# A change to a kernel

A Trainium2 kernel in Tile. Each change is traced through the code before it is run; then its result is given, and at the end why.

## The inputs

From the reference program:

~~~python
D_MODEL = 2048
BATCH = 1
SEQ = 256
DEPTH = 1
DEC_BATCH = 8
DEC_SEQ = 1
PAST_LEN = 2048
PAGE_SIZE = 128
D_MIX = D_MODEL
D_A = D_MIX // 2
D_B = D_MIX - D_A
H_A = 4
DK = D_A // H_A
DV = D_A // H_A
G_B = 8
CONV_W = 3
D_FF = 5504
CHUNK = 64
GATE_CAP = 15.0
EPS = 1e-6
D_IN_TOT = 4 * D_A + 2 * H_A + 3 * D_B
kernel_name = "hymba_mlstm_shortconv_macaron_step"
_drawn_inputs = setup_inputs
def setup_inputs(seed: int = 0) -> dict:
    key = jax.random.key(seed)
    ks = iter(jax.random.split(key, 32))
    f32 = jnp.float32
    def nrm(shape, scale):
        return jax.random.normal(next(ks), shape, f32) * scale
    def gain(shape):
        return 1.0 + nrm(shape, 0.05)
    b_in = jax.random.normal(next(ks), (DEPTH, H_A), f32) * 0.1
    b_fg = 3.0 + jax.random.normal(next(ks), (DEPTH, H_A), f32) * 0.1
    return {
        "x_prompt": nrm((BATCH, SEQ, D_MODEL), 1.0),
        "x_sample": nrm((DEC_BATCH, DEC_SEQ, D_MODEL), 1.0),
        "state_mlstm_C": nrm((DEPTH, DEC_BATCH, H_A, DK, DV), 0.1),
        "state_mlstm_n": nrm((DEPTH, DEC_BATCH, H_A, DK), 0.1),
        "state_mlstm_m": nrm((DEPTH, DEC_BATCH, H_A), 1.0),
        "state_conv": nrm((DEPTH, DEC_BATCH, CONV_W - 1, D_B), 1.0),
        "norm_ffn1": gain((DEPTH, D_MODEL)),
        "ffn1_gate": nrm((DEPTH, D_MODEL, D_FF), D_MODEL ** -0.5),
        "ffn1_up": nrm((DEPTH, D_MODEL, D_FF), D_MODEL ** -0.5),
        "ffn1_down": nrm((DEPTH, D_FF, D_MODEL), D_FF ** -0.5),
        "norm_mix": gain((DEPTH, D_MODEL)),
        "w_in": nrm((DEPTH, D_MODEL, D_IN_TOT), D_MODEL ** -0.5),
        "b_gates": jnp.concatenate([b_in, b_fg], axis=-1),
        "conv_w": nrm((DEPTH, CONV_W, D_B), CONV_W ** -0.5),
        "conv_b": nrm((DEPTH, D_B), 0.02),
        "norm_mlstm": gain((DEPTH, D_A)),
        "norm_conv": gain((DEPTH, D_B)),
        "w_out": nrm((DEPTH, D_MIX, D_MODEL), D_MIX ** -0.5),
        "norm_ffn2": gain((DEPTH, D_MODEL)),
        "ffn2_gate": nrm((DEPTH, D_MODEL, D_FF), D_MODEL ** -0.5),
        "ffn2_up": nrm((DEPTH, D_MODEL, D_FF), D_MODEL ** -0.5),
        "ffn2_down": nrm((DEPTH, D_FF, D_MODEL), D_FF ** -0.5),
        "norm_final": gain((D_MODEL,)),
    }
def setup_inputs(seed=0):
    import zlib
    import numpy as np
    out = dict(_drawn_inputs(seed))
    spreads = {}
    factors = {'conv_b': 4.82, 'norm_mlstm': 3.775, 'norm_ffn2': 3.65}
    for name, (base, spread) in spreads.items():
        noise = np.random.default_rng([zlib.crc32(name.encode()), seed]).standard_normal(out[name].shape)
        drawn = base * np.exp(spread * noise) if base else spread * noise
        out[name] = __import__('jax').numpy.asarray(drawn.astype(out[name].dtype))
    for name, factor in factors.items():
        out[name] = (out[name] * factor).astype(out[name].dtype)
    return out
~~~

## The kernel

This version passes the check below.

~~~python
from contextlib import ExitStack
import concourse.bass as bass
import concourse.tile as tile
from concourse import mybir
from concourse.masks import make_identity
from concourse._compat import with_exitstack
F32 = mybir.dt.float32
F32R = mybir.dt.float32r
AF = mybir.ActivationFunctionType
ALU = mybir.AluOpType
D = 2048
KB = D // 128
SEQ = 256
NS = 8
T = SEQ + NS
DFF = 5504
NFB = DFF // 128
HALVES = (range(0, 22), range(22, NFB))
DA = 1024
NH = 4
HD = 256
EPS = 1e-6
CAP = 15.0
RS = {n: (2.0 * n) ** (-1.0 / 3.0) for n in (D, HD, 128)}
WK = 8
AHEAD = 3
FIRST = [(0, 1), (1, 1)] + [(k, 2) for k in range(2, KB, 2)]
V_N1, V_MIX, V_N2, V_FIN = 0, 16, 32, 48
V_ML, V_NC, V_CB, V_CW = 64, 72, 80, 88
NV = 112
Q, K, V, O, GB, GC, XC = (8 * i for i in range(7))
def head_blocks(hd):
    return [p + 2 * hd + i for p in (Q, K, V) for i in range(2)]
def conv_blocks(cb):
    return [GC + cb, XC + cb, GB + cb]
MIX_ORDER = "h0 c0 h1 c1 h2 c2 h3 c3 c4 c5 c6 c7 o0 o1 o2 o3 o4 o5 o6 o7".split()
def mix_blocks(item):
    n = int(item[1])
    return {"h": head_blocks, "c": conv_blocks, "o": lambda ob: [O + ob]}[item[0]](n)
def weight_plan(a):
    plan = []
    def add(key, src, n, m=128):
        parts = -(-n // WK)
        cut = [n * i // parts for i in range(parts + 1)]
        for k0, k1 in zip(cut, cut[1:]):
            plan.append((key, src[:, k0:k1, :], k1 - k0, m, False))
    def ffn(layer, first):
        gu, d = a[f"w{layer}gu"], a[f"w{layer}d"]
        for half, blocks in enumerate(HALVES):
            for j in blocks:
                if j >= first:
                    add((layer, "g", j), gu[j, 0], KB)
                    add((layer, "u", j), gu[j, 1], KB)
            for db in range(KB):
                b0, b1 = blocks[0], blocks[-1] + 1
                add((layer, "d", half, db), d[db][:, b0:b1, :], b1 - b0)
    four = a["w1gu"][0:2].rearrange("j g p k m -> p (j g) k m")
    for k0, n in FIRST:
        plan.append(("four", four[:, :, k0 : k0 + n, :], 4 * n, 128, True))
    ffn("1", 2)
    add("gates", a["wg"], KB, 64)
    for item in MIX_ORDER:
        for b in mix_blocks(item):
            add(("in", b), a["win"][b], KB)
    for db in range(KB):
        add(("out", db), a["wout"][db], KB)
    ffn("2", 0)
    return plan
@with_exitstack
def hymba_step(ctx: ExitStack, tc: tile.TileContext, a: dict):
    nc = tc.nc
    PSUM = bass.MemoryType.PSUM
    const = ctx.enter_context(tc.tile_pool(name="const", bufs=1))
    hpool = ctx.enter_context(tc.tile_pool(name="hpool", bufs=1))
    xpool = ctx.enter_context(tc.tile_pool(name="xpool", bufs=1))
    wpool = ctx.enter_context(tc.tile_pool(name="wpool", bufs=3))
    tmp = ctx.enter_context(tc.tile_pool(name="tmp", bufs=2))
    psum = ctx.enter_context(tc.tile_pool(name="psum", bufs=4, space=PSUM))
    vecs = const.tile([128, NV], F32, name="vecs")
    h = []
    hpair = []
    for kb in range(0, KB, 2):
        t = hpool.tile([128, 2, T], F32, name=f"h{kb}", tag=f"h{kb}")
        hpair.append(t)
        h += [t[:, 0, :], t[:, 1, :]]
    bg = const.tile([64, 1], F32, name="bg")
    nc.gpsimd.dma_start(bg, a["bg"])
    ctx.enter_context(tc.manual_schedule())
    nc.sync.dma_start(vecs, a["vecs"])
    warm = const.tile([128, 1], F32, name="warm")
    nc.vector.memset(warm, 0.0)
    nc.scalar.copy(warm, warm)
    ones = const.tile([128, 128], F32, name="ones")
    nc.vector.memset(ones, 1.0)
    zeros = const.tile([128, SEQ], F32, name="zeros")
    nc.vector.memset(zeros, 0.0)
    eps = {}
    for n, s in RS.items():
        eps[n] = const.tile([128, 1], F32, name=f"eps{n}")
        nc.vector.memset(eps[n], EPS / (s * s))
    ident = const.tile([128, 128], F32, name="ident")
    make_identity(nc, ident)
    plan = weight_plan(a)
    ready = []
    def fetch():
        if not plan:
            return
        key, src, n, m, four = plan.pop(0)
        raw = wpool.tile([128, WK, 128], F32, tag="wraw", name="wraw", bufs=4)[:, :n, :m]
        dst = raw.rearrange("p (f k) m -> p f k m", f=4) if four else raw
        nc.sync.dma_start(dst, src)
        hi = wpool.tile([128, WK, 128], F32R, tag="whi", name="whi", bufs=AHEAD + 1)
        nc.scalar.copy(hi[:, :n, :m], raw)
        lo = wpool.tile([128, WK, 128], F32R, tag="wlo", name="wlo", bufs=AHEAD + 1)
        nc.vector.tensor_tensor(
            lo[:, :n, :m], raw, hi[:, :n, :m].bitcast(F32), op=ALU.subtract
        )
        ready.append((key, hi, lo, n))
    seq, agenda = [0], {}
    def at(delta, fn, *args):
        agenda.setdefault(int(seq[0]) + delta, []).append((fn, args))
    def tick(step=None):
        if step is None:
            seq[0] = int(seq[0]) + 1
        else:
            seq[0] += step
        for fn, args in agenda.pop(seq[0], []):
            fn(*args)
    def bank():
        return psum.tile([128, 512], F32, tag="ps", name="ps", bufs=8)
    def three(ps, wh, wl, xk, first, last):
        nc.tensor.matmul(ps, wh, xk[:, 0, :], start=first, stop=False)
        nc.tensor.matmul(ps, wh, xk[:, 1, :], start=False, stop=False)
        nc.tensor.matmul(ps, wl, xk[:, 0, :], start=False, stop=last)
    def product(key, x, order, m=128):
        tick()
        ps = bank()[:m, :T]
        k, half = 0, 0.5
        while k < len(order):
            while plan and len(ready) < AHEAD:
                fetch()
            got, hi, lo, n = ready.pop(0)
            assert got == key, (got, key)
            for i in range(n):
                three(
                    ps, hi[:, i, :m], lo[:, i, :m], x[order[k]], k == 0, k == len(order) - 1
                )
                k += 1
            fetch()
            tick(half)
            half = 0
        return ps
    def products4(x, ahead):
        ps = [bank()[:, :T] for _ in range(4)]
        ahead(FIRST[0])
        fetch()
        for g, (k0, n) in enumerate(FIRST):
            if g + 1 < len(FIRST):
                ahead(FIRST[g + 1])
                fetch()
            else:
                while len(ready) < AHEAD + 1:
                    fetch()
            _, hi, lo, _ = ready.pop(0)
            for k in range(n):
                for j in range(4):
                    three(
                        ps[j], hi[:, n * j + k, :], lo[:, n * j + k, :], x[k0 + k],
                        k0 + k == 0, k0 + k == KB - 1,
                    )
        return ps
    def t264(tag, bufs=2, p=128):
        return tmp.tile([p, T], F32, tag=tag, name=tag, bufs=bufs)
    def split(dst, src, gain=None):
        if gain is None:
            nc.scalar.copy(dst[:, 0, :], src)
            nc.vector.tensor_tensor(
                dst[:, 1, :], src, dst[:, 0, :].bitcast(F32), op=ALU.subtract
            )
        else:
            nc.scalar.activation(dst[:, 0, :], src, AF.Copy, scale=gain)
            nc.vector.scalar_tensor_tensor(
                dst[:, 1, :], src, gain, dst[:, 0, :].bitcast(F32),
                op0=ALU.mult, op1=ALU.subtract,
            )
    def rsqrt(out, ssum, n):
        s = RS[n]
        y = t264("rs_y", 1)
        w = ssum.shape[-1]
        nc.scalar.activation(
            y[:, :w], ssum, AF.Abs_reciprocal_sqrt, bias=eps[n], scale=1.0 / (n * s * s)
        )
        q = t264("rs_q", 1)
        nc.vector.scalar_tensor_tensor(
            q[:, :w], y[:, :w], -1.0, y[:, :w], op0=ALU.mult, op1=ALU.mult
        )
        nc.vector.scalar_tensor_tensor(
            q[:, :w], ssum, n * EPS, q[:, :w], op0=ALU.add, op1=ALU.mult
        )
        nc.vector.scalar_tensor_tensor(
            out, q[:, :w], 3.0 * n * s * s, y[:, :w], op0=ALU.add, op1=ALU.mult
        )
    def column_sums(*src):
        ps = bank()[:, : src[0].shape[-1]]
        for i, s in enumerate(src):
            nc.tensor.matmul(ps, ones, s, start=(i == 0), stop=(i == len(src) - 1))
        return ps
    class Norm:
        def __init__(self, tag, col):
            self.tag, self.col, self.x, self.acc = tag, col, [None] * KB, None
        def block(self, kb, by_dve=False):
            self.cut(kb)
            self.square(kb, by_dve)
        def cut(self, kb):
            x = xpool.tile([128, 2, T], F32R, tag=f"x{kb}", name=f"x{self.tag}{kb}")
            split(x, h[kb], vecs[:, self.col + kb : self.col + kb + 1])
            self.x[kb] = x
            return x
        def square(self, kb, by_dve=False):
            eng = nc.vector if by_dve else nc.gpsimd
            if self.acc is None:
                self.acc = t264("acc", 1)
                eng.tensor_tensor(self.acc, h[kb], h[kb], op=ALU.mult)
            else:
                sq = t264("sq")
                eng.tensor_tensor(sq, h[kb], h[kb], op=ALU.mult)
                nc.gpsimd.tensor_tensor(self.acc, self.acc, sq, op=ALU.add)
        def finish(self, *rest):
            self.r = t264("rstd", 1)
            rsqrt(self.r, column_sums(self.acc, *rest), D)
    def ffn(layer, norm, done, start=None):
        with tc.tile_pool(name=f"act_{norm.tag}", bufs=1) as apool:
            first = True
            for half, blocks in enumerate(HALVES):
                act = {}
                for i, j in enumerate(blocks):
                    if start is not None and j < 2:
                        if j == 0:
                            ps4 = start()
                        pg, pu = ps4[2 * j : 2 * j + 2]
                    else:
                        pg = product((layer, "g", j), norm.x, range(KB))
                        pu = None
                    if first:
                        norm.finish()
                        first = False
                    zg = t264("ta")
                    nc.vector.tensor_tensor(zg, pg, norm.r, op=ALU.mult)
                    sg = t264("tb")
                    nc.scalar.activation(sg, zg, AF.Silu)
                    if pu is None:
                        pu = product((layer, "u", j), norm.x, range(KB))
                    zu = t264("tc")
                    nc.vector.tensor_tensor(zu, pu, norm.r, op=ALU.mult)
                    nc.vector.tensor_tensor(zu, zu, sg, op=ALU.mult)
                    t = apool.tile([128, 2, T], F32R, tag=f"a{i}", name=f"a{i}")
                    split(t, zu)
                    act[j] = t
                for db in range(KB):
                    ps = product((layer, "d", half, db), act, list(blocks))
                    nc.vector.scalar_tensor_tensor(
                        h[db], ps, 0.5, h[db], op0=ALU.mult, op1=ALU.add
                    )
                    if half == 1:
                        done(db)
    n1 = Norm("1", V_N1)
    def ahead(part):
        k0, n = part
        nc.sync.dma_start(
            hpair[k0 // 2][:, k0 % 2 : k0 % 2 + n, :], a["xt"][:, k0 : k0 + n, :]
        )
        for kb in range(k0, k0 + n):
            n1.block(kb, kb % 2 == 0)
    nm = Norm("m", V_MIX)
    ffn("1", n1, nm.block, lambda: products4(n1.x, ahead))
    n2 = Norm("2", V_N2)
    mix(tc, a, nm, n2, h, dict(
        const=const, tmp=tmp, psum=psum, ident=ident, ones=ones, zeros=zeros, vecs=vecs, bg=bg,
        product=product, split=split, rsqrt=rsqrt, column_sums=column_sums, t264=t264,
        bank=bank, at=at, tick=tick,
    ))
    nf = Norm("f", V_FIN)
    def done(kb):
        gain = vecs[:, V_FIN + kb : V_FIN + kb + 1]
        if kb < KB - 1:
            nf.square(kb)
            nc.scalar.activation(h[kb], h[kb], AF.Copy, scale=gain)
        else:
            sq = t264("sq")
            nc.vector.tensor_tensor(sq, h[kb], h[kb], op=ALU.mult)
            nf.finish(sq)
            nc.scalar.activation(h[kb], h[kb], AF.Copy, scale=gain)
    ffn("2", n2, done)
    for kb in range(KB):
        nc.vector.tensor_tensor(h[kb], h[kb], nf.r, op=ALU.mult)
        if kb < 2:
            nc.sync.dma_start(a["yt"][:, kb, :], h[kb])
        elif kb % 2:
            nc.sync.dma_start(a["yt"][:, kb - 1 : kb + 1, :], hpair[kb // 2])
def mix(tc, a, nm, n2, h, e):
    nc = tc.nc
    const, tmp, psum, vecs, zeros, ones = (
        e["const"], e["tmp"], e["psum"], e["vecs"], e["zeros"], e["ones"])
    ident, bg = e["ident"], e["bg"]
    product, split, rsqrt, column_sums, t264 = (
        e["product"], e["split"], e["rsqrt"], e["column_sums"], e["t264"])
    bank, at, tick = e["bank"], e["at"], e["tick"]
    all_k = range(KB)
    def project(b, out=None, tag="ta"):
        ps = product(("in", b), nm.x, all_k)
        z = out if out is not None else t264(tag)
        nc.vector.tensor_tensor(z, ps, nm.r, op=ALU.mult)
        return z
    outer = ExitStack()
    keep = outer.enter_context(tc.tile_pool(name="keep", bufs=1))
    x3 = [None] * 16
    for cb in range(8):
        x3[8 + cb] = keep.tile([128, 2, T], F32R, tag=f"yb{cb}", name=f"yb{cb}")
    ha = [keep.tile([128, 2, T], F32, tag=f"ha{i}", name=f"ha{i}") for i in range(NH)]
    inner = ExitStack()
    mp = inner.enter_context(tc.tile_pool(name="mixp", bufs=1))
    psg = product("gates", nm.x, all_k, m=64)
    nm.finish()
    zg = t264("ta", p=64)
    nc.vector.tensor_tensor(zg, psg, nm.r[:64], op=ALU.mult)
    bg15 = const.tile([64, 1], F32, name="bg15")
    nc.vector.tensor_scalar_mul(bg15, bg, 1.0 / CAP)
    gl = mp.tile([64, T], F32, name="gl")
    la, lb, lc = (t264(tag, p=64) for tag in ("tb", "tc", "yc"))
    f = slice(32, 64)
    rows = mp.tile([8, 2 * HD + 2], F32, tag="r", name="rows")
    rows = rows[:4, : 2 * SEQ].rearrange("p (j t) -> p j t", j=2)
    drows = tc.dram_tile([4, 2, SEQ], F32, name="drows")
    icol = mp.tile([128, 2, 4], F32, name="icol")
    sm = mp.tile([8, 6, 4], F32, name="sm")
    mi, ms, si, wi, em, rd = (sm[:, i, :] for i in range(6))
    m0 = mp.tile([8, 4], F32, name="m0")
    nc.gpsimd.dma_start(m0, a["m0"])
    buf = mp.tile([128, 8, NS, 2], F32, name="buf")
    nc.gpsimd.dma_start(buf, a["conv0"])
    cvp = mp.tile([128, 8, 2], F32, name="cvp")
    cvs = mp.tile([128, 8, NS, 2], F32, name="cvs")
    def gates_cap():
        nc.scalar.activation(zg, zg, AF.Tanh, bias=bg15, scale=1.0 / CAP)
        nc.vector.tensor_scalar_mul(gl, zg, CAP)
        nc.scalar.activation(la[f], gl[f], AF.Abs)
        nc.scalar.activation(la[f], la[f], AF.Exp, scale=-1.0)
    def gates_log():
        nc.vector.tensor_scalar_add(lb[f], la[f], 2.0)
        nc.vector.reciprocal(lb[f], lb[f])
        nc.vector.tensor_tensor(la[f], la[f], lb[f], op=ALU.mult)
        nc.vector.tensor_tensor(lb[f], la[f], la[f], op=ALU.mult)
        nc.vector.tensor_scalar_mul(lc[f], lb[f], 1.0 / 15.0)
    def gates_series():
        for n in (13, 11, 9, 7, 5, 3):
            nc.vector.scalar_tensor_tensor(
                lc[f], lc[f], 1.0 / n, lb[f], op0=ALU.add, op1=ALU.mult
            )
    def gates_rows():
        nc.vector.scalar_tensor_tensor(lc[f], lc[f], 1.0, la[f], op0=ALU.add, op1=ALU.mult)
        nc.vector.tensor_scalar_min(lb[f], gl[f], 0.0)
        nc.vector.scalar_tensor_tensor(gl[f], lc[f], -2.0, lb[f], op0=ALU.mult, op1=ALU.add)
        nc.vector.tensor_copy(rows[:, 0, :], gl[32:36, :SEQ])
        nc.vector.tensor_tensor_scan(
            rows[:, 1, :], rows[:, 0, :], gl[0:4, :SEQ], 0.0, op0=ALU.add, op1=ALU.max
        )
        nc.gpsimd.dma_start(drows, rows)
        nc.gpsimd.dma_start(a["m_p"], rows[:, 1, SEQ - 1 : SEQ])
    def gates_by_token():
        pst = bank()
        for sb in range(2):
            nc.tensor.transpose(
                pst[:, 64 * sb : 64 * sb + 64], gl[:, 128 * sb : 128 * sb + 128], ident[:64, :64]
            )
        nc.tensor.transpose(pst[:8, 128:192], gl[:, SEQ:T], ident[:64, :64])
        nc.vector.tensor_copy(
            icol, pst[:, 0:128].rearrange("p (s c) -> p s c", s=2)[:, :, 0:4]
        )
        gs = mp.tile([8, 64], F32, name="gs")
        nc.vector.tensor_copy(gs, pst[:8, 128:192])
        nc.vector.tensor_tensor(mi, gs[:, 32:36], m0, op=ALU.add)
        nc.vector.tensor_tensor(ms, mi, gs[:, 0:4], op=ALU.max)
        nc.vector.tensor_tensor(si, mi, ms, op=ALU.subtract)
        nc.vector.tensor_tensor(wi, gs[:, 0:4], ms, op=ALU.subtract)
        nc.scalar.activation(sm[:, 2:4, :], sm[:, 2:4, :], AF.Exp)
        nc.scalar.activation(em, ms, AF.Exp, scale=-1.0)
        nc.gpsimd.dma_start(a["m_s"], ms)
    for n, fn in enumerate((gates_cap, gates_log, gates_series, gates_rows, gates_by_token)):
        at(n + 1, fn)
    class Head:
        def __init__(self, hd):
            self.hd = hd
            self.n = mp.tile([8, HD], F32, tag="n", name="n")
            nc.gpsimd.dma_start(self.n, a["n0"][:, hd])
            at(4, self.load_decays)
            at(5, self.mask_log_f)
            at(6, self.decays)
            at(7, self.mask_decays)
            qkv = []
            for n, b in enumerate(head_blocks(hd)):
                t = mp.tile([128, T], F32, tag=f"qkv{n}", name="qkv", bufs=2)
                qkv.append(project(b, out=t))
            self.q, self.k, self.v = qkv[:2], qkv[2:4], qkv[4:]
            at(1, self.samples)
            at(2, self.scores)
            at(3, self.by_token)
            at(4, self.outputs)
            at(5, self.state)
            self.rb, self.c = [], []
            for n in range(4):
                at(3.5 + n, self.sample_update, n)
                at(4.5 + n, self.sample_output, n)
                at(2 + n, self.sample_rows, n)
                at(2 + n, self.sample_state, n)
            at(9, self.squares)
            at(10, self.norm)
        def load_decays(self):
            self.bc = mp.tile([128, 2, SEQ], F32, tag="bc", name="bc", bufs=1)
            nc.gpsimd.dma_start(self.bc, drows[self.hd].partition_broadcast(128))
        def mask_log_f(self):
            self.ex = []
            for sb in range(2):
                w = SEQ - 128 * sb
                x = mp.tile([128, w], F32, tag=f"ex{sb}", name="ex", bufs=2)
                nc.gpsimd.affine_select(
                    x, self.bc[:, 0, 128 * sb :], pattern=[[1, w]], compare_op=ALU.is_gt,
                    fill=0.0, base=0, channel_multiplier=-1,
                )
                self.ex.append(x)
        def decays(self):
            for sb, x in enumerate(self.ex):
                w = SEQ - 128 * sb
                nc.vector.tensor_tensor_scan(
                    x, x, zeros[:, :w], icol[:, sb, self.hd : self.hd + 1],
                    op0=ALU.add, op1=ALU.add,
                )
                nc.vector.tensor_tensor(x, x, self.bc[:, 1, 128 * sb :], op=ALU.subtract)
                nc.scalar.activation(x, x, AF.Exp)
            self.emb = mp.tile([128, SEQ], F32, tag="emb", name="emb", bufs=2)
            nc.scalar.activation(self.emb, self.bc[:, 1, :], AF.Exp, scale=-1.0)
        def mask_decays(self):
            for sb, x in enumerate(self.ex):
                nc.gpsimd.affine_select(
                    x, x, pattern=[[1, SEQ - 128 * sb]], compare_op=ALU.is_ge,
                    fill=0.0, base=0, channel_multiplier=-1,
                )
        def scores(self):
            ps = bank()
            for sb in range(2):
                w = SEQ - 128 * sb
                for i in range(2):
                    nc.tensor.matmul(
                        ps[:, 256 * sb : 256 * sb + w],
                        self.k[i][:, 128 * sb : 128 * sb + 128], self.q[i][:, 128 * sb : SEQ],
                        start=(i == 0), stop=(i == 1),
                    )
            self.p = []
            for sb in range(2):
                w = SEQ - 128 * sb
                t = mp.tile([128, w], F32, tag=f"p{sb}", name="p")
                nc.vector.scalar_tensor_tensor(
                    t, ps[:, 256 * sb : 256 * sb + w], 1.0 / 16.0, self.ex[sb],
                    op0=ALU.mult, op1=ALU.mult,
                )
                self.p.append(t)
        def by_token(self):
            pk, pv = bank(), bank()
            for sb in range(2):
                for i in range(2):
                    c = slice(256 * sb + 128 * i, 256 * sb + 128 * i + 128)
                    s = slice(128 * sb, 128 * sb + 128)
                    nc.tensor.transpose(pk[:, c], self.k[i][:, s], ident)
                    nc.tensor.transpose(pv[:, c], self.v[i][:, s], ident)
            self.vt = vt = mp.tile([128, 2, HD + 1], F32, tag="vt", name="vt")
            nc.gpsimd.memset(vt[:, :, HD : HD + 1], 1.0)
            self.kt = kt = mp.tile([128, 2, HD], F32, tag="kt", name="kt")
            for sb in range(2):
                w = SEQ - 128 * sb
                nc.vector.tensor_scalar(
                    kt[:, sb, :], pk[:, 256 * sb : 256 * sb + 256],
                    self.ex[sb][:, w - 1 : w], 1.0 / 16.0, op0=ALU.mult, op1=ALU.mult,
                )
            nc.scalar.copy(vt[:, :, :HD], pv.rearrange("p (s c) -> p s c", s=2))
        def outputs(self):
            pn, pd = bank(), bank()
            for sb in range(2):
                nc.tensor.matmul(
                    pd[:, 128 * sb : 256], ones, self.p[sb], start=(sb == 0), stop=(sb == 1)
                )
            for eb in range(2):
                for sb in range(2):
                    nc.tensor.matmul(
                        pn[:, 256 * eb + 128 * sb : 256 * eb + 256],
                        self.vt[:, sb, 128 * eb : 128 * eb + 128], self.p[sb],
                        start=(sb == 0), stop=(sb == 1),
                    )
            den = mp.tile([128, SEQ], F32, tag="den", name="den")
            nc.scalar.activation(den, pd[:, :SEQ], AF.Abs)
            nc.vector.tensor_tensor(den, den, self.emb, op=ALU.max)
            nc.vector.reciprocal(den, den)
            for eb in range(2):
                nc.vector.tensor_tensor(
                    ha[self.hd][:, eb, :SEQ], pn[:, 256 * eb : 256 * eb + 256], den, op=ALU.mult
                )
        def state(self):
            co = mp.tile([128, 2, HD + 1], F32, tag="co", name="co")
            for db in range(2):
                pc = bank()
                for sb in range(2):
                    nc.tensor.matmul(
                        pc[:, : HD + 1], self.kt[:, sb, 128 * db : 128 * db + 128],
                        self.vt[:, sb, :], start=(sb == 0), stop=(sb == 1),
                    )
                nc.scalar.copy(co[:, db, :], pc[:, : HD + 1])
            nc.gpsimd.dma_start(a["c_p"][:, self.hd], co)
        def samples(self):
            hd, pq = self.hd, bank()
            for i in range(2):
                nc.tensor.transpose(
                    pq[:8, 128 * i : 128 * i + 128], self.q[i][:, SEQ:T], ident
                )
                nc.tensor.transpose(
                    pq[:8, 256 + 128 * i : 384 + 128 * i], self.k[i][:, SEQ:T], ident
                )
            self.vs = vs = mp.tile([128, 2, NS], F32, tag="vs", name="vs", bufs=2)
            for i in range(2):
                nc.gpsimd.tensor_copy(vs[:, i, :], self.v[i][:, SEQ:T])
            r = mp.tile([8, 2 * HD + 2], F32, tag="r", name="r")
            nc.vector.tensor_copy(r[:, :HD], pq[:8, :HD])
            nc.vector.tensor_scalar(
                r[:, HD : 2 * HD], pq[:8, HD : 2 * HD], wi[:, hd : hd + 1], 1.0 / 16.0,
                op0=ALU.mult, op1=ALU.mult,
            )
            nn = self.n
            nc.vector.scalar_tensor_tensor(
                nn, nn, si[:, hd : hd + 1], r[:, HD : 2 * HD], op0=ALU.mult, op1=ALU.add
            )
            junk = mp.tile([128, HD], F32, tag="jk", name="jk")[:8]
            rdh = rd[:, hd : hd + 1]
            nc.vector.scalar_tensor_tensor(
                junk, nn, 1.0, r[:, :HD], op0=ALU.mult, op1=ALU.mult, accum_out=rdh
            )
            nc.vector.tensor_scalar(mi[:, hd : hd + 1], rdh, -1.0, None, op0=ALU.mult)
            nc.vector.tensor_tensor(rdh, rdh, mi[:, hd : hd + 1], op=ALU.max)
            nc.vector.tensor_tensor(rdh, rdh, em[:, hd : hd + 1], op=ALU.max)
            nc.vector.reciprocal(r[:, 2 * HD + 1 : 2 * HD + 2], rdh)
            nc.vector.tensor_copy(r[:, 2 * HD : 2 * HD + 1], si[:, hd : hd + 1])
            self.dr = tc.dram_tile([8, 2 * HD + 2], F32, name=f"dr{hd}")
            nc.gpsimd.dma_start(self.dr, r)
            nc.gpsimd.dma_start(a["n_s"][:, hd], nn)
        def sample_state(self, n):
            c = mp.tile([128, 2, 2, HD], F32, tag="cs", name="cs", bufs=3)
            nc.gpsimd.dma_start(
                c, a["c0"][2 * n : 2 * n + 2, self.hd].rearrange("b p e d -> p b e d")
            )
            self.c.append(c)
        def sample_rows(self, n):
            rb = mp.tile([128, 2, 2 * HD + 2], F32, tag="rb", name="rb", bufs=3)
            nc.gpsimd.dma_start(rb, self.dr[2 * n : 2 * n + 2].partition_broadcast(128))
            self.rb.append(rb)
        def sample_update(self, n):
            rb, c = self.rb[n], self.c[n]
            for b in range(2):
                wk = rb[:, b, HD : 2 * HD]
                vk = mp.tile([128, HD], F32, tag="vk", name="vk", bufs=2)
                for eb, out in enumerate((vk, wk)):
                    nc.scalar.activation(
                        out, wk, AF.Copy, scale=self.vs[:, eb, 2 * n + b : 2 * n + b + 1]
                    )
                nc.scalar.activation(
                    c[:, b], c[:, b], AF.Copy, scale=rb[:, b, 2 * HD : 2 * HD + 1]
                )
                for eb, add in enumerate((vk, wk)):
                    nc.gpsimd.tensor_tensor(c[:, b, eb], c[:, b, eb], add, op=ALU.add)
        def sample_output(self, n):
            rb, c = self.rb[n], self.c[n]
            nc.gpsimd.dma_start(
                a["c_s"][2 * n : 2 * n + 2, self.hd].rearrange("b p e d -> p b e d"), c
            )
            num = mp.tile([128, 2, 2], F32, tag="num", name="num", bufs=2)
            jk = mp.tile([128, HD], F32, tag="jk", name="jk", bufs=1)
            for b in range(2):
                for eb in range(2):
                    nc.vector.scalar_tensor_tensor(
                        jk, c[:, b, eb, :], 1.0, rb[:, b, :HD], op0=ALU.mult, op1=ALU.mult,
                        accum_out=num[:, eb, b : b + 1],
                    )
            for eb in range(2):
                nc.vector.tensor_tensor(
                    ha[self.hd][:, eb, SEQ + 2 * n : SEQ + 2 * n + 2], num[:, eb, :],
                    rb[:, :, 2 * HD + 1], op=ALU.mult,
                )
        def squares(self):
            x = ha[self.hd]
            self.sq, sq1 = t264("rs"), t264("rs_q", 1)
            for i, t in enumerate((self.sq, sq1)):
                nc.gpsimd.tensor_tensor(t, x[:, i, :], x[:, i, :], op=ALU.mult)
            nc.gpsimd.tensor_tensor(self.sq, self.sq, sq1, op=ALU.add)
        def norm(self):
            x, rs = ha[self.hd], t264("rs")
            rsqrt(rs, column_sums(self.sq), HD)
            for i in range(2):
                nc.vector.tensor_tensor(x[:, i, :], x[:, i, :], rs, op=ALU.mult)
    def conv(cb):
        zc = project(GC + cb, tag="ta")
        zx = project(XC + cb, tag="tb")
        u = mp.tile([128, SEQ + 2 + 3 * NS], F32, tag="u", name="u", bufs=2)
        us = u[:, SEQ + 2 :].rearrange("p (b j) -> p b j", j=3)
        nc.gpsimd.memset(u[:, 0:2], 0.0)
        nc.vector.tensor_tensor(u[:, 2 : SEQ + 2], zc[:, :SEQ], zx[:, :SEQ], op=ALU.mult)
        nc.gpsimd.tensor_copy(us[:, :, 0:2], buf[:, cb])
        nc.vector.tensor_tensor(us[:, :, 2], zc[:, SEQ:], zx[:, SEQ:], op=ALU.mult)
        nc.gpsimd.tensor_copy(cvp[:, cb, :], u[:, SEQ : SEQ + 2])
        nc.gpsimd.tensor_copy(cvs[:, cb], us[:, :, 1:3])
        y = t264("yc")
        for dst, tap in (
            (y[:, :SEQ], lambda j: u[:, j : j + SEQ]),
            (y[:, SEQ:], lambda j: us[:, :, j]),
        ):
            col = lambda j: vecs[:, V_CW + 8 * j + cb : V_CW + 8 * j + cb + 1]
            nc.scalar.activation(
                dst, tap(0), AF.Identity, bias=vecs[:, V_CB + cb : V_CB + cb + 1], scale=col(0)
            )
            for j in (1, 2):
                nc.vector.scalar_tensor_tensor(
                    dst, tap(j), col(j), dst, op0=ALU.mult, op1=ALU.add
                )
        zb = project(GB + cb, tag="tc")
        nc.vector.tensor_tensor(y, y, zb, op=ALU.mult)
        sq = t264("sq")
        nc.gpsimd.tensor_tensor(sq, y, y, op=ALU.mult)
        def norm():
            rs = t264("rs")
            rsqrt(rs, column_sums(sq), 128)
            nc.vector.scalar_tensor_tensor(
                y, y, vecs[:, V_NC + cb : V_NC + cb + 1], rs, op0=ALU.mult, op1=ALU.mult
            )
            split(x3[8 + cb], y)
        at(3, norm)
    def gate(ob):
        zo = project(O + ob, tag="ta")
        so = t264("tb")
        nc.scalar.activation(so, zo, AF.Sigmoid)
        t = ha[ob // 2][:, ob % 2, :]
        nc.vector.scalar_tensor_tensor(
            t, t, vecs[:, V_ML + ob : V_ML + ob + 1], so, op0=ALU.mult, op1=ALU.mult
        )
    last = max(i for i, item in enumerate(MIX_ORDER) if item[0] != "o") + 1
    for item in MIX_ORDER[:last]:
        {"h": Head, "c": conv, "o": gate}[item[0]](int(item[1]))
    nc.gpsimd.dma_start(a["conv_p"], cvp)
    nc.gpsimd.dma_start(a["conv_s"], cvs)
    inner.close()
    with tc.tile_pool(name="x3a", bufs=1, reuse_waits="tile") as x3p:
        def cut(ob):
            x3[ob] = x3p.tile([128, 2, T], F32R, tag=f"xa{ob}", name=f"xa{ob}")
            split(x3[ob], ha[ob // 2][:, ob % 2, :])
        tail = [int(item[1]) for item in MIX_ORDER[last:]]
        for ob in range(8):
            if ob not in tail:
                at(1, cut, ob)
        for ob in tail:
            gate(ob)
            cut(ob)
        order = list(range(8, 16)) + list(range(8))
        for db in range(KB):
            ps = product(("out", db), x3, order)
            nc.vector.tensor_tensor(h[db], h[db], ps, op=ALU.add)
            n2.block(db)
    outer.close()
def _f(x):
    import numpy as np
    return np.ascontiguousarray(x)
def _blocks(w, cols=128):
    k, n = w.shape
    return _f(w.reshape(k // 128, 128, n // cols, cols).transpose(2, 1, 0, 3))
def _cols(v):
    return v.reshape(-1, 128).T
def kernel(**inputs):
    import numpy as np
    import concourse.bacc as bacc
    from concourse.bass_utils import run_bass_kernel_spmd
    i = {k: np.asarray(v) for k, v in inputs.items()}
    arrays = {}
    x = np.concatenate([i["x_prompt"].reshape(SEQ, D), i["x_sample"].reshape(NS, D)], 0)
    arrays["xt"] = _f(x.T.reshape(KB, 128, T).transpose(1, 0, 2))
    for n in "12":
        g, u = _blocks(i[f"ffn{n}_gate"][0]), _blocks(i[f"ffn{n}_up"][0])
        arrays[f"w{n}gu"] = np.stack([g, u], 1)
        arrays[f"w{n}d"] = _blocks(i[f"ffn{n}_down"][0])
    w = i["w_in"][0]
    g0, c0 = 4 * DA, 4 * DA + 2 * NH
    wg = np.zeros((D, 64), w.dtype)
    wg[:, 0:4], wg[:, 32:36] = w[:, g0 : g0 + 4], w[:, g0 + 4 : c0]
    arrays["wg"] = _blocks(wg, 64)[0]
    arrays["win"] = _blocks(np.concatenate([w[:, :g0], w[:, c0:]], 1))
    order = list(range(8, 16)) + list(range(8))
    wo = i["w_out"][0].reshape(KB, 128, D)[order].reshape(D, D)
    arrays["wout"] = _blocks(wo)
    bg = np.zeros((64, 1), w.dtype)
    bg[0:4, 0], bg[32:36, 0] = i["b_gates"][0, :4], i["b_gates"][0, 4:]
    arrays["bg"] = bg
    arrays["vecs"] = _f(np.concatenate(
        [_cols(i["norm_ffn1"][0]), _cols(i["norm_mix"][0]), _cols(i["norm_ffn2"][0]),
         _cols(i["norm_final"]), _cols(i["norm_mlstm"][0]), _cols(i["norm_conv"][0]),
         _cols(i["conv_b"][0])] + [_cols(i["conv_w"][0, j]) for j in range(3)], 1))
    arrays["c0"] = _f(
        i["state_mlstm_C"][0].reshape(NS, NH, HD, 2, 128).transpose(0, 1, 4, 3, 2))
    arrays["n0"] = _f(i["state_mlstm_n"][0])
    arrays["m0"] = _f(i["state_mlstm_m"][0])
    arrays["conv0"] = _f(i["state_conv"][0].reshape(NS, 2, 8, 128).transpose(3, 2, 0, 1))
    outs = {
        "yt": (128, KB, T), "c_p": (128, NH, 2, HD + 1), "m_p": (NH, 1), "conv_p": (128, 8, 2),
        "c_s": (NS, NH, 128, 2, HD), "n_s": (NS, NH, HD), "m_s": (NS, NH),
        "conv_s": (128, 8, NS, 2),
    }
    nc = bacc.Bacc("TRN2", target_bir_lowering=False, num_devices=1)
    feed, aps = {}, {}
    for name, arr in arrays.items():
        feed[f"in_{name}"] = arr
        aps[name] = nc.dram_tensor(f"in_{name}", arr.shape, F32, kind="ExternalInput").ap()
    for name, shape in outs.items():
        aps[name] = nc.dram_tensor(f"out_{name}", shape, F32, kind="ExternalOutput").ap()
    with tile.TileContext(nc) as tc:
        hymba_step(tc, aps)
    got = run_bass_kernel_spmd(nc, [feed], core_ids=[0]).results[0]
    o = {name: np.asarray(got[f"out_{name}"]).reshape(shape) for name, shape in outs.items()}
    y = o["yt"].transpose(2, 1, 0).reshape(T, D)
    cp = o["c_p"].transpose(1, 2, 0, 3).reshape(NH, HD, HD + 1)
    cs = o["c_s"].transpose(0, 1, 4, 3, 2).reshape(NS, NH, HD, HD)
    return (
        _f(y[:SEQ].reshape(1, SEQ, D)),
        _f(y[SEQ:].reshape(NS, 1, D)),
        _f(cp[None, None, :, :, :HD]),
        _f(cp[None, None, :, :, HD]),
        _f(o["m_p"].reshape(1, 1, NH)),
        _f(o["conv_p"].transpose(2, 1, 0).reshape(1, 1, 2, DA)),
        _f(cs[None]),
        _f(o["n_s"][None]),
        _f(o["m_s"][None]),
        _f(o["conv_s"].transpose(2, 3, 1, 0).reshape(1, NS, 2, DA)),
    )
~~~

## The check

Each version is built for the chip and then run in the instruction-level simulator with its race detector on. The run must end, and the outputs must be finite and agree with the reference within bounds. A version can fail by a data race, a semaphore race, a deadlock, NaN or inf, wrong values, a read of memory that it has not written, or a refusal by the build. The simulator fills memory that was never written with NaN and refuses most reads of bytes that still belong to an earlier tile. Tile gives a tile its slot at its first write; tiles of one tag take their slots in the order in which the code first writes them, while other ready work may be reordered; a deadlock over slots is found when the kernel is built.

## Change 1, to the kernel above

~~~diff
--- before.py
+++ after.py
@@ -33,7 +33,7 @@
     return [p + 2 * hd + i for p in (Q, K, V) for i in range(2)]
 def conv_blocks(cb):
     return [GC + cb, XC + cb, GB + cb]
-MIX_ORDER = "h0 c0 h1 c1 h2 c2 h3 c3 c4 c5 c6 c7 o0 o1 o2 o3 o4 o5 o6 o7".split()
+MIX_ORDER = "h0 c0 o0 o1 h1 c1 o2 o3 h2 c2 o4 o5 h3 c3 c4 c5 c6 c7 o6 o7".split()
 def mix_blocks(item):
     n = int(item[1])
     return {"h": head_blocks, "c": conv_blocks, "o": lambda ob: [O + ob]}[item[0]](n)
@@ -317,6 +317,8 @@
     for cb in range(8):
         x3[8 + cb] = keep.tile([128, 2, T], F32R, tag=f"yb{cb}", name=f"yb{cb}")
     ha = [keep.tile([128, 2, T], F32, tag=f"ha{i}", name=f"ha{i}") for i in range(NH)]
+    so = {}
+    normed = set()
     inner = ExitStack()
     mp = inner.enter_context(tc.tile_pool(name="mixp", bufs=1))
     psg = product("gates", nm.x, all_k, m=64)
@@ -408,12 +410,12 @@
             at(5, self.state)
             self.rb, self.c = [], []
             for n in range(4):
-                at(3.5 + n, self.sample_update, n)
-                at(4.5 + n, self.sample_output, n)
+                at(3.5 + 1.5 * n, self.sample_update, n)
+                at(4.5 + 1.5 * n, self.sample_output, n)
                 at(2 + n, self.sample_rows, n)
-                at(2 + n, self.sample_state, n)
-            at(9, self.squares)
-            at(10, self.norm)
+                at(1 + n if n < 3 else 5, self.sample_state, n)
+            at(10.5, self.squares)
+            at(12, self.norm)
         def load_decays(self):
             self.bc = mp.tile([128, 2, SEQ], F32, tag="bc", name="bc", bufs=1)
             nc.gpsimd.dma_start(self.bc, drows[self.hd].partition_broadcast(128))
@@ -601,6 +603,10 @@
             rsqrt(rs, column_sums(self.sq), HD)
             for i in range(2):
                 nc.vector.tensor_tensor(x[:, i, :], x[:, i, :], rs, op=ALU.mult)
+            normed.add(self.hd)
+            for ob in (2 * self.hd, 2 * self.hd + 1):
+                if ob in so:
+                    gated(ob)
     def conv(cb):
         zc = project(GC + cb, tag="ta")
         zx = project(XC + cb, tag="tb")
@@ -639,13 +645,16 @@
         at(3, norm)
     def gate(ob):
         zo = project(O + ob, tag="ta")
-        so = t264("tb")
-        nc.scalar.activation(so, zo, AF.Sigmoid)
+        so[ob] = keep.tile([128, T], F32, tag="so", name="so", bufs=2)
+        nc.scalar.activation(so[ob], zo, AF.Sigmoid)
+        if ob // 2 in normed:
+            gated(ob)
+    def gated(ob):
         t = ha[ob // 2][:, ob % 2, :]
         nc.vector.scalar_tensor_tensor(
-            t, t, vecs[:, V_ML + ob : V_ML + ob + 1], so, op0=ALU.mult, op1=ALU.mult
-        )
-    last = max(i for i, item in enumerate(MIX_ORDER) if item[0] != "o") + 1
+            t, t, vecs[:, V_ML + ob : V_ML + ob + 1], so[ob], op0=ALU.mult, op1=ALU.mult
+        )
+    last = 1 + max(i for i, item in enumerate(MIX_ORDER) if item[0] != "o")
     for item in MIX_ORDER[:last]:
         {"h": Head, "c": conv, "o": gate}[item[0]](int(item[1]))
     nc.gpsimd.dma_start(a["conv_p"], cvp)
~~~

### Trace

1. The diff, hunk by hunk.
 - `MIX_ORDER`: gates o0 to o5 move between heads and convs; o6 and o7 remain last. This touches the weight plan, the tick numbers and the tail list.
 - `so = {}`, `normed = set()`: Python state only.
 - `Head.__init__`: updates move to +3.5, 5, 6.5, 8; outputs to +4.5, 6, 7.5, 9; states to +1, 2, 3, 5; squares to +10.5; norm to +12. Tags cs, rb, vk, num, rs, rs_q.
 - `Head.norm`: marks the head and calls `gated` for gates already computed.
 - `gate`: the sigmoid goes to `keep` tag so, bufs=2, [128, 264] F32, and `gated` holds the multiply.
 - `last`: same expression, rewritten.

2. Does the weight order still match? `weight_plan` loops over the same `MIX_ORDER` as the consumer, and the body runs `MIX_ORDER[:last]` and then the tail. The last non-o item is c7, so tail = [6, 7]. `assert got == key` holds for every block.

3. Ticks. `product` does `tick()` (integer), then `tick(0.5)` after chunk one and `tick(0)` after chunk two, since 16 blocks make two chunks of 8. Every integer and every half is therefore visited, and 5.0 equals 5 as a key. Let B be the last tick of h0. Then c0 is B+1..3, o0 4, o1 5, h1 6..11, c1 12..14, o2 15, o3 16, h2 17..22, c2 23..25, o4 26, o5 27, h3 28..33, c3 34..36, c4 37..39, c5 40..42, c6 43..45, c7 46..48, o6 49, o7 50, out0 51. All new deltas are multiples of 0.5, so none is skipped.

4. Is every list entry present when it is used? `self.rb` is filled at +2, 3, 4, 5 and `self.c` at +1, 2, 3, 5. Update 0 at 3.5, update 1 at 5 (needs entries from 3 and 2), update 2 at 6.5 (from 4 and 3), update 3 at 8 (from 5 and 5). `self.dr` and `self.vs` come from `samples` at +1, ahead of the first `sample_rows`. The expression `1 + n if n < 3 else 5` parses as `(1 + n) if n < 3 else 5`. No index is out of range.

5. Can the cs or rb slots (bufs=3) deadlock? Head 0: three cs tiles at 1, 2, 3; the fourth at 5 needs c[0], whose last readers are in `sample_output(0)` at 4.5, already written in code. The rb tile at 5 reuses rb[0], also last read at 4.5. Those DVE reads wait on the Pool adds of 3.5, which precede the Pool-queued DMA of tick 5, so there is no loop. Head 1 first asks for cs at B+12 and rb at B+13; head 0 finished at B+9. vk and num (bufs=2) are consumed as they are made. The vs tile of head 0 is last read at B+8, and head 1 writes the next at B+12.

6. Does a head start on a buffer the previous one still uses? Head 1 begins at B+5: the n tile was last used in `samples` and its DMA at B+1. `load_decays(1)` runs at B+9, and head 0 read bc at its own `decays`, before B+1. The r tile of head 1 is written at B+12, after head 0's `sample_rows` at B+5, which read DRAM anyway. The jk tile is used by `samples` at +1 and outputs to +9, never across heads. At B+12 the order is `mask_decays(1)`, head 0's `norm`, then `samples(1)`; `scores(1)` is at B+13, after the mask.

7. Is ha complete before squares and norm? `outputs` writes columns 0..255 at +4, and `sample_output(3)` writes columns 262..263 at +9. `squares` is at +10.5 and `norm` at +12. All eight sample columns are therefore written first.

8. Could a conv norm take the rs slot between `squares` and `norm`? Tag rs has two buffers, rs_q one. Windows: B+10.5..12, 21.5..23, 32.5..34, 43.5..45. Conv norms fall at 6, 17, 28, 39, 42, 45, 48, 51. At 45 head 3's norm was registered at B+33 and c5's at B+42, so the head's runs first: sum tile in one slot, its rs in the other, then c5's rs takes the first, whose reader `column_sums(self.sq)` is already in code. rs_q's square is consumed at 10.5 before `rsqrt` asks for it. This closes.

9. Conv temporaries: c5's sq is read at B+45, and c6's sq is allocated after its third projection at 45.5. The yc tiles overlap by two at most, equal to bufs. Gates take only one ta between convs, each ta being read at once.

10. so ring: so[0] is written at B+4 and so[1] at B+5, both read in head 0's `norm` at B+12; so[2] and so[3] come at 15 and 16, read at 23; so[4] and so[5] at 26 and 27, read at 34; so[6] and so[7] in the tail, after normed contains 3 (tick 45), so `gated` follows immediately. Never more than two are live. Does any gate multiply twice or not at all? For 0..5, `ob // 2 in normed` is false at the gate and `ob in so` is true at the norm. For 6 and 7 the reverse. Each multiplies once.

11. Names: `so[ob] = ...` subscripts the outer dict and makes no local. `gated` is a closure of `mix`, defined before the loop makes any head. Operands of `gated` are SBUF F32 tensors starting at partition 0 with a [128,1] scalar, legal for DVE; the sigmoid writes SBUF from SBUF.

12. The tail: `at(1, cut, ob)` for 0..5 now really fires, in `tick()` of gate 6 (B+49), after x3a is opened. Head norms and gates 0..5 were done by B+34. `cut(6)` and `cut(7)` follow their gates. Is x3[15] ready for out0? c7's norm is at B+51, run by the `tick()` at the head of `product(("out", 0))`, before its first matmul. It reads y and sq from tmp, not from the closed mixp; `n2.block(1)` asks for sq only afterwards. Head 3's last mixp use is at or before B+42, and conv's by 48, both before `inner.close()`.

13. Space, bytes per partition padded to 32. const 2688; hpool 8·2112 = 16896; xpool 16·2112 = 33792; wpool 12·4096 = 49152; tmp 16·1056 = 16896: 119424. keep: 12·2112 = 25344 plus so 2·1056 = 2112: 27456. mixp: gl 1056, r 2080, icol/sm/m0 160, buf/cvp/cvs 1088, gs 256, n 1024, qkv 12672, bc 2048, ex 3072, emb 2048, p 1536, vt 2080, kt 2048, den 1024, co 2080, vs 128, jk 1024, cs 12288, rb 12384, vk 2048, num 64, u 2304: 64512. Total 211392. The Trainium skill's SBUF page gives about 208 KiB usable, leaving about 1,400 bytes. It fits, narrowly. The x3a and ffn phases need less.

14. PSUM: one more `column_sums` position changes, but each bank is still consumed right after its matmuls, and a product takes its own bank after `tick()`. Eight buffers suffice, and each tile occupies its own bank.

15. Weighing: no fault found. The riskiest new access is the so ring held across ticks, closed by `norm` at B+12 reading so[0] and so[1] before `gate(2)` at B+15. The residual risk is the SBUF margin of about 1,400 bytes. The forecast is a pass.

Verdict before the run: it passes the check (chance of passing: 88 in 100).

### Result

The version passed the check.

## Why change 1 passed

A near version deadlocked:

~~~text
DeadlockException: Deadlock detected!
Tile cs_9552 (needed by I-9553, InstDMACopy from kernel.py::555) is waiting for a slot of tag 'cs' (without tag= or offset=, a tile's tag is its name) of pool 'mixp' (bufs=3); all of that tag's slots are held by cs_9283, cs_9359, cs_9456.
Tile wraw_9925 (needed by I-9926, InstDMACopy from kernel.py::111) is waiting for a slot of tag 'wraw' (without tag= or offset=, a tile's tag is its name) of pool 'wpool' (bufs=4); all of that tag's slots are held by wraw_9766, wraw_9808, wraw_9841, wraw_9880.
If the tiles on a line above must be live at the same time, raise bufs= for their tag or give some of them another tag.
[cut]
~~~

From that version to this one:

~~~diff
--- before.py
+++ after.py
@@ -414,5 +414,5 @@
                 at(4.5 + 1.5 * n, self.sample_output, n)
                 at(2 + n, self.sample_rows, n)
-                at(1 + n, self.sample_state, n)
+                at(1 + n if n < 3 else 5, self.sample_state, n)
             at(10.5, self.squares)
             at(12, self.norm)
~~~

The tight place is the `cs` ring, `bufs=3`, with four tiles per head. Counting ticks from the head's last projection, the first three are loaded at 1, 2 and 3. The fourth needs the slot of `c[0]`, whose last readers (the `a["c_s"]` DMA and the DVE products) are written in `sample_output(0)` at 4.5. `at(1 + n if n < 3 else 5, self.sample_state, n)` puts the fourth first write at 5, after those readers.

The near version's `at(1 + n, ...)` put it at 4. Its load is a `nc.gpsimd.dma_start`, and so is the store in `sample_output(0)` that must come before the slot is free. The load therefore stood before the store that frees its slot. The message names this tag: `cs_9552` waits while `cs_9283`, `cs_9359` and `cs_9456` hold all three slots, likely `c[0]` to `c[2]` of one head. The `wraw` line is likely the knock-on: weight work behind the stuck point cannot release its four slots.

The rule is slot order in the code: under `tc.manual_schedule()`, a tile's first write must follow every use, on the same engine, of the tile whose slot it takes. The kernel before the change kept it with `at(2 + n, ...)`, also 5 for n = 3. The near version gives no program, so nothing reaches a chip.

The trace in hindsight. Step 5 decided it: fourth `cs` tile at 5, last use of `c[0]` at 4.5. Some statements are false, none affecting the outcome. Step 6: "the order is `mask_decays(1)`, head 0's `norm`, then `samples(1)`"; head 0's `norm` was registered at B, `mask_decays(1)` at B+5, so `norm` runs first. Step 9: "Gates take only one ta between convs"; two gates stand between c0 and c1, so two. Step 12: "Head norms and gates 0..5 were done by B+34"; head 3's norm is at B+45, only those of heads 0 to 2 are done by then. The SBUF sum recounts to 211392 bytes, and the pass settles the doubt over its margin of about 1,400 bytes for the build. The `so` ring of step 10 also recounts correctly.

To carry over. When a change moves loads or their consumers on a tick agenda, compare, for each ring with fewer slots than tiles in flight, the tick of the first write that reuses a slot with the tick of the old tile's last reader. Do it to the half tick, above all where load and releasing store are both issued from the same queue.
